# A change to a kernel

A Trainium2 kernel in raw Bass. Each change is traced through the code before it is run; then its result is given, and at the end why.

## The inputs

From the reference program:

~~~python
D_MODEL = 1024
BATCH = 1
SEQ = 512
DEPTH = 1
RET_HEADS = 4
RET_DK = 128
RET_DV = 128
RET_WIDTH = RET_HEADS * RET_DV
RET_CHUNK = 128
ROPE_BASE = 10000.0
DIFF_HEADS = 4
DIFF_DK = 64
DIFF_DV = 128
DIFF_WIDTH = DIFF_HEADS * DIFF_DV
Q_BLOCK = 128
MIX_WIDTH = RET_WIDTH + DIFF_WIDTH
COL_SIZES = (RET_HEADS * RET_DK, RET_HEADS * RET_DK, RET_WIDTH, RET_WIDTH,
             DIFF_HEADS * 2 * DIFF_DK, DIFF_HEADS * 2 * DIFF_DK, DIFF_WIDTH)
IN_COLS = sum(COL_SIZES)
COL_SPLITS = tuple(int(s) for s in np.cumsum(COL_SIZES)[:-1])
PEER_HEADS = 8
PEER_N_KEYS = 128
PEER_N_EXPERTS = PEER_N_KEYS * PEER_N_KEYS
PEER_D_QUERY = 256
PEER_D_HALF = PEER_D_QUERY // 2
PEER_TOPK = 16
PEER_TOKEN_CHUNK = 128
DEEPNORM_ALPHA = (2.0 * DEPTH) ** 0.25
DEEPNORM_BETA = (8.0 * DEPTH) ** -0.25
LN_EPS = 1e-5
kernel_name = "hymba_retnet_diffattn_peer_deepnorm"
_drawn_inputs = setup_inputs
def setup_inputs(seed: int = 0) -> dict:
    key = jax.random.key(seed)
    ks = jax.random.split(key, 24)
    nrm = lambda k, shape, s: jax.random.normal(k, shape, jnp.float32) * s
    L = DEPTH
    beta = DEEPNORM_BETA
    col_scale = jnp.concatenate([
        jnp.full((COL_SIZES[0] + COL_SIZES[1],), 1.0),
        jnp.full((COL_SIZES[2],), beta),
        jnp.full((COL_SIZES[3] + COL_SIZES[4] + COL_SIZES[5],), 1.0),
        jnp.full((COL_SIZES[6],), beta),
    ]).astype(jnp.float32)
    w_in = nrm(ks[1], (L, D_MODEL, IN_COLS), D_MODEL ** -0.5) * col_scale
    return {
        "x": nrm(ks[0], (BATCH, SEQ, D_MODEL), 1.0),
        "w_in": w_in,
        "ret_gn_g": 1.0 + nrm(ks[2], (L, RET_WIDTH), 0.02),
        "ret_gn_b": nrm(ks[3], (L, RET_WIDTH), 0.02),
        "diff_lambda_q1": nrm(ks[4], (L, DIFF_DK), 0.1),
        "diff_lambda_k1": nrm(ks[5], (L, DIFF_DK), 0.1),
        "diff_lambda_q2": nrm(ks[6], (L, DIFF_DK), 0.1),
        "diff_lambda_k2": nrm(ks[7], (L, DIFF_DK), 0.1),
        "diff_subln_g": 1.0 + nrm(ks[8], (L, DIFF_WIDTH), 0.02),
        "w_out": nrm(ks[9], (L, MIX_WIDTH, D_MODEL), MIX_WIDTH ** -0.5 * beta),
        "ln1_g": 1.0 + nrm(ks[10], (L, D_MODEL), 0.02),
        "ln1_b": nrm(ks[11], (L, D_MODEL), 0.02),
        "peer_w_query": nrm(ks[12], (L, D_MODEL, PEER_HEADS * PEER_D_QUERY), D_MODEL ** -0.5),
        "peer_sub_keys": nrm(ks[13], (L, PEER_HEADS, 2, PEER_N_KEYS, PEER_D_HALF), PEER_D_HALF ** -0.5),
        "peer_u": nrm(ks[14], (L, PEER_N_EXPERTS, D_MODEL), D_MODEL ** -0.5),
        "peer_v": nrm(ks[15], (L, PEER_N_EXPERTS, D_MODEL), beta),
        "ln2_g": 1.0 + nrm(ks[16], (L, D_MODEL), 0.02),
        "ln2_b": nrm(ks[17], (L, D_MODEL), 0.02),
    }
def setup_inputs(seed=0):
    import zlib
    import numpy as np
    out = dict(_drawn_inputs(seed))
    spreads = {}
    factors = {'ret_gn_g': 3.17, 'ret_gn_b': 3.066, 'diff_subln_g': 2.763, 'ln2_g': 2.856, 'ln2_b': 2.874}
    for name, (base, spread) in spreads.items():
        noise = np.random.default_rng([zlib.crc32(name.encode()), seed]).standard_normal(out[name].shape)
        drawn = base * np.exp(spread * noise) if base else spread * noise
        out[name] = __import__('jax').numpy.asarray(drawn.astype(out[name].dtype))
    for name, factor in factors.items():
        out[name] = (out[name] * factor).astype(out[name].dtype)
    return out
~~~

## The kernel

This version passes the check below. Parts that the changes do not touch are left out, as marked.

~~~python
import concourse.bass as bass
from concourse import mybir
from contextlib import ExitStack
fp32 = mybir.dt.float32
i32 = mybir.dt.int32
u32 = mybir.dt.uint32
ALU = mybir.AluOpType
ACT = mybir.ActivationFunctionType
AX = mybir.AxisListType
P = 128
S = 512
D = 1024
KD = D // P
NB = S // P
H = 4
HW = 512
DK = 64
HC = 16
PH = 8
TOPK = 16
E = PH * TOPK
ALPHA = 2.0 ** 0.25
LAMBDA_INIT = 0.8 - 0.6
EPS = 1e-5
LOWEST = -3.0e38
MASKED = -1.0e30
WAVES = [[0], [1, 2, 3]]
NW = 2
RING = 8
HALF = RING // 2
LAG = 40
U_GROUPS = E // RING
V_GROUPS = (E - LAG) // RING
MIXED = (NB - 1) * E // HALF
TAIL = LAG // RING
AT_V, AT_MIXED = U_GROUPS, U_GROUPS + V_GROUPS
AT_TAIL = AT_MIXED + MIXED
QUARTER = E // 4
PERIOD = QUARTER // HALF
PE_SLOTS = [3, 5, 7]
DVE_SLOT = 1
DVE_TAIL = [r for r in range(RING) if r not in PE_SLOTS]
RQ, RK, RV, RG, DQ, DKK, DV = range(7)
WIN, WOUT, WQ = 7, 2, 4
PER_WAVE = WIN + WOUT + WQ
def proj_fills():
    out = []
    for w, blocks in enumerate(WAVES):
        for g in range(WIN):
            if g in (DQ, DKK):
                out += [(w, g, h, "act") for h in (range(H) if w else [None])]
            else:
                out += [(w, g, b, "dve" if g in (RQ, RK, RG) else "act") for b in blocks]
    return out
FILLS = proj_fills()
def takes(n, who):
    return sum(f[3] == who for f in FILLS[:n])
def rots(n):
    return sum(f[1] in (RQ, RK) for f in FILLS[:n])
def gates(n):
    return sum(f[1] == RG for f in FILLS[:n])
def tiles_before(b):
    return b * (b + 1) // 2
def turn_of(b):
    return (b * E - (E - LAG)) // HALF
def build(nc, x, xT, w_in, ret_gn_g, ret_gn_b, lq1, lk1, lq2, lk2, subln_g, w_out, ln1_g, ln1_b,
          w_query, keysT, peer_u, peer_v, ln2_g, ln2_b, decay, rope, ident_in, mask_in, decay_far, out):
    ctx = ExitStack()
    with ctx:
        def sb(name, shape, dt=fp32):
            return ctx.enter_context(nc.sbuf_tensor(name, shape, dt))
        def sem(name):
            return ctx.enter_context(nc.semaphore(name))
# ... lines 74 to 88 left out
        ident = sb("ident", [P, P])
        mask = sb("mask", [P, P])
        ring = sb("ring", [P, RING, D])
# ... lines 92 to 111 left out
        gate = sb("gate", [P, NB * E])
        diag = sb("diag", [P, 2, len(PE_SLOTS), P])
# ... lines 114 to 129 left out
        W = ctx.enter_context(nc.psum_tensor("W", [P, 4, HW], fp32))
        X = ctx.enter_context(nc.psum_tensor("X", [P, D], fp32))
        ACC = ctx.enter_context(nc.psum_tensor("ACC", [P, D], fp32))
# ... lines 133 to 143 left out
        row_landed = [sem(f"row_landed{i}") for i in range(RING)]
# ... lines 145 to 170 left out
        diag_ready = sem("diag_ready")
        lam_exp_ready = sem("lam_exp_ready")
        diag_tick = sem("diag_slot_checked")
# ... lines 174 to 182 left out
        slot_used = [sem(f"slot_used{i}") for i in range(RING)]
        weights_ready = sem("weights_ready")
        low_added = sem("low_added")
        sum_read = sem("sum_read")
# ... lines 187 to 193 left out
        def wslot(w, i):
            n = w * PER_WAVE + i
            return n % NW, 16 * (n // NW + 1)
        @block.sync
        def _(sp):
            def wait_used(w, i):
                if i < WIN:
                    sp.wait_ge(proj_ready, sum(f[:2] <= (w, i) for f in FILLS))
                elif i < WIN + WOUT:
                    sp.wait_ge(mixer_ready, 2 * WAVES[w][-1] + i - WIN + 1)
                else:
                    s = i - WIN - WOUT
                    sp.wait_ge(query_ready, (4 + 4 * (s + 1)) if w else s + 1)
            def load_w(w, i):
                n = w * PER_WAVE + i
                if n >= NW:
                    wait_used(*divmod(n - NW, PER_WAVE))
                if i < WIN:
                    src = w_in[:, i * HW:(i + 1) * HW]
                elif i < WIN + WOUT:
                    src = w_out[:, (i - WIN) * HW:(i - WIN + 1) * HW]
                else:
                    j = i - WIN - WOUT
                    src = w_query[:, j * HW:(j + 1) * HW]
                src = src.rearrange("(k p) n -> p k n", p=P)
                sp.dma_start(wt[:, n % NW, :, :], src).then_inc(w_landed[n % NW], 16)
            xT_k = xT.rearrange("(k p) t -> p k t", p=P)
            x_b = x.rearrange("(b p) d -> p b d", p=P)
            sp.dma_start(actT[:, :, 0:P], xT_k[:, :, 0:P]).then_inc(xT_landed, 16)
            load_w(0, 0)
            sp.dma_start(rp[:], rope.rearrange("c (b p) n -> p c b n", p=P)).then_inc(rope_landed, 16)
            sp.dma_start(ident[:], ident_in).then_inc(rope_landed, 16)
            for i in range(1, WIN):
                load_w(0, i)
            for i, v in enumerate((lq1, lk1, lq2, lk2)):
                sp.dma_start(lam_in[:, i, :], v.partition_broadcast(P)).then_inc(lam_landed, 16)
            sp.dma_start(mask[:], mask_in).then_inc(tabs_landed, 16)
            sp.dma_start(dec[:], decay).then_inc(tabs_landed, 16)
            for i, v in enumerate((ret_gn_g, ret_gn_b, subln_g)):
                sp.dma_start(gn[:, i, :], v.partition_broadcast(P)).then_inc(tabs_landed, 16)
            load_w(0, WIN)
            sp.dma_start(xs[:, 0, :], x_b[:, 0, :]).then_inc(x_landed, 16)
            load_w(0, WIN + 1)
            for i, v in enumerate((ln1_g, ln1_b)):
                sp.dma_start(lng[:, i, :], v.partition_broadcast(P)).then_inc(ln1_landed, 16)
            sp.dma_start(keys[:], keysT).then_inc(keys_landed, 16)
            load_w(0, WIN + WOUT)
            sp.dma_start(actT[:, :, P:S], xT_k[:, :, P:S]).then_inc(xT_rest_landed, 16)
            load_w(0, WIN + WOUT + 1)
            sp.dma_start(xs[:, 1:NB, :], x_b[:, 1:NB, :]).then_inc(x_rest_landed, 16)
            for i in range(WIN + WOUT + 2, PER_WAVE):
                load_w(0, i)
            for i in range(PER_WAVE):
                load_w(1, i)
            sp.wait_ge(x1_ready, NB)
            for i, v in enumerate((ln2_g, ln2_b)):
                sp.dma_start(lng[:, i, :], v.partition_broadcast(P)).then_inc(ln2_landed, 16)
            for b in range(NB):
                sp.wait_ge(block_done, b + 1)
                sp.dma_start(out[b * P:(b + 1) * P, :], xs[:, b, :]).then_inc(stored, 16)
            sp.wait_ge(stored, 16 * NB)
        @block.gpsimd
        def _(pool):
            nc.gpsimd.iota(iota_i[:], pattern=[[1, TOPK]], base=0, channel_multiplier=0).then_inc(iota_ready, 1)
            for r in range(RING):
                nc.gpsimd.sem_inc(slot_used[r], 1)
            def fetch(table, r, half, c, n):
                pool.wait_ge(slot_used[r], n + 1)
                nc.gpsimd.sem_inc(staged_tick, 1)
                pool.indirect_dma_start(
                    out=ring[:, r, :], out_offset=None, in_=table,
                    in_offset=bass.IndirectOffsetOnAxis(ap=stage[:, half, c:c + 1], axis=0),
                ).then_inc(row_landed[r], 16)
            def one_table(table, first, n, half, staged_before):
                nc.gpsimd.tensor_copy(stage[:, half, :], idx[:, bass.ds(first, RING)]).then_inc(staged, 1)
                pool.wait_ge(staged, staged_before + 1)
                for r in range(RING):
                    fetch(table, r, half, r, n)
            def both_tables(first_u, first_v, n, half, staged_before):
                nc.gpsimd.tensor_copy(stage[:, half, 0:HALF], idx[:, bass.ds(first_u, HALF)]).then_inc(staged, 1)
                nc.gpsimd.tensor_copy(stage[:, half, HALF:RING], idx[:, bass.ds(first_v, HALF)]).then_inc(staged, 1)
                pool.wait_ge(staged, staged_before + 2)
                for r in range(RING):
                    fetch(peer_v if r % 2 else peer_u, r, half, r // 2 + HALF * (r % 2), n)
            per = QUARTER // RING
            with pool.Fori(0, 4) as quarter:
                pool.wait_ge(experts_ready, quarter + 1)
                for j in range(per):
                    n = quarter * per + j
                    one_table(peer_u, quarter * QUARTER + j * RING, n, j % 2, n)
            for i in range(V_GROUPS):
                n = AT_V + i
                one_table(peer_v, i * RING, n, n % 2, n)
            with pool.Fori(0, MIXED // PERIOD) as quarter:
                pool.wait_ge(experts_ready, quarter + 5)
                for j in range(PERIOD):
                    both_tables(quarter * QUARTER + (E + j * HALF), quarter * QUARTER + (E - LAG + j * HALF),
                                quarter * PERIOD + (AT_MIXED + j), (AT_MIXED + j) % 2,
                                quarter * (2 * PERIOD) + (AT_MIXED + 2 * j))
            for i in range(TAIL):
                n = AT_TAIL + i
                one_table(peer_v, NB * E - LAG + i * RING, n, n % 2, AT_MIXED + 2 * MIXED + i)
        @block.tensor
        def _(pe):
            fill = [0]
            def turn(n):
                pe.wait_ge(rot_ready, n + 1)
                if n:
                    pe.wait_ge(rot_taken, n)
                for h in range(H):
                    last = nc.tensor.transpose(W[:, 3, h * P:(h + 1) * P], work[:, h * P:(h + 1) * P], ident[:])
                last.then_inc(rot_turned, 1)
            def project(w, blocks):
                toks = slice(blocks[0] * P, (blocks[-1] + 1) * P)
                n_tok = len(blocks) * P
                turned = 0
                for g in range(WIN):
                    slot, landed = wslot(w, g)
                    pe.wait_ge(w_landed[slot], landed)
                    wide_tile = g in (DQ, DKK)
                    parts = (range(H) if w else [None]) if wide_tile else blocks
                    for part in parts:
                        n = fill[0]
                        assert FILLS[n][:3] == (w, g, part)
                        if n >= 3:
                            who = FILLS[n - 3][3]
                            pe.wait_ge(proj_taken_act if who == "act" else proj_taken_dve, takes(n - 2, who))
                        bank = W[:, n % 3, :]
                        if not wide_tile:
                            for k in range(KD):
                                last = nc.tensor.matmul(bank, actT[:, k, part * P:(part + 1) * P],
                                                        wt[:, slot, k, :], start=(k == 0), stop=(k == KD - 1))
                        else:
                            for h in (range(H) if part is None else [part]):
                                at = h * P if part is None else 0
                                for k in range(KD):
                                    last = nc.tensor.matmul(bank[:, at:at + n_tok], wt[:, slot, k, h * P:(h + 1) * P],
                                                            actT[:, k, toks], start=(k == 0), stop=(k == KD - 1))
                        last.then_inc(proj_ready, 1)
                        fill[0] += 1
                        if n and FILLS[n - 1][0] == w and FILLS[n - 1][1] in (RQ, RK):
                            turn(rots(n) - 1)
                return
            def retention(w, b):
                q = b - WAVES[w][0]
                for jb in range(b + 1):
                    n = tiles_before(b) + jb
                    if jb < 2:
                        if b in (0, 1):
                            pe.wait_ge(proj_taken_act, takes(fill[0], "act"))
                            pe.wait_ge(proj_taken_dve, takes(fill[0], "dve"))
                            pe.wait_ge(rot_taken, rots(fill[0]))
# ... lines 346 to 361 left out
            def diff(w, b):
                q = b - WAVES[w][0]
                keys_n = (b + 1) * P
                def score(h):
                    if h:
                        pe.wait_ge(exps_ready, H * b + h)
                    for c in range(2):
                        last = nc.tensor.matmul(W[:, c, 0:keys_n], dqT[c * DK:(c + 1) * DK, h, q * P:(q + 1) * P],
                                                dkT[c * DK:(c + 1) * DK, h, 0:keys_n], start=True, stop=True)
                    last.then_inc(diff_scored, 1)
                score(0)
                for h in range(H):
                    if h < H - 1:
                        score(h + 1)
                    n = H * b + h
                    pe.wait_ge(a_ready, n + 1)
                    if n and h:
                        pe.wait_ge(a_taken, n)
                    for kb in range(b + 1):
                        last = nc.tensor.transpose(W[:, 3, kb * P:(kb + 1) * P], probs[:, 0, kb * P:(kb + 1) * P], ident[:])
                    last.then_inc(a_turned, 1)
                    pe.wait_ge(a_taken, n + 1)
# ... lines 384 to 389 left out
            def mixer_out(w, b):
                pe.wait_ge(mix_ready, b + 1)
                for half in range(2):
                    for k in range(4):
                        c = 4 * half + k
                        last = nc.tensor.transpose(W[:, half, k * P:(k + 1) * P], work[:, c * P:(c + 1) * P], ident[:])
                    last.then_inc(mix_turned, 1)
                pe.wait_ge(mix_taken, 2 * (b + 1))
                for half in range(2):
                    slot, landed = wslot(w, WIN + half)
                    pe.wait_ge(w_landed[slot], landed)
                    for k in range(KD):
                        last = nc.tensor.matmul(W[:, 2 + half, :], mixT[:, k, :], wt[:, slot, k, :],
                                                start=(k == 0), stop=(k == KD - 1))
                    last.then_inc(mixer_ready, 1)
                pe.wait_ge(x1_ready, b + 1)
                for half in range(2):
                    for k in range(4):
                        c = 4 * half + k
                        last = nc.tensor.transpose(W[:, half, k * P:(k + 1) * P], xs[:, b, c * P:(c + 1) * P], ident[:])
                    last.then_inc(x1_turned, 1)
            def query(w, blocks):
                n_tok = len(blocks) * P
                toks = slice(blocks[0] * P, (blocks[-1] + 1) * P)
                pe.wait_ge(x1_taken, 2 * (blocks[-1] + 1))
                pe.wait_ge(keys_landed, 16)
                fq = 16 if w else 4
                for s in range(WQ):
                    slot, landed = wslot(w, WIN + WOUT + s)
                    pe.wait_ge(w_landed[slot], landed)
                    for i in range(4):
                        n = (4 + 4 * s + i) if w else s
                        if (w or i == 0) and n - (4 if w else 0) >= 2:
                            pe.wait_ge(query_taken, n - 1)
                        dst = W[:, 2 + n % 2, 0:n_tok] if w else W[:, 2 + n % 2, i * P:(i + 1) * P]
                        for k in range(KD):
                            last = nc.tensor.matmul(dst, wt[:, slot, k, i * P:(i + 1) * P], actT[:, k, toks],
                                                    start=(k == 0), stop=(k == KD - 1))
                        if w or i == 3:
                            last.then_inc(query_ready, 1)
                    pe.wait_ge(query_taken, (4 + 4 * (s + 1)) if w else s + 1)
                    for j in range(len(blocks)):
                        n = (4 if w else 0) + s * len(blocks) + j
                        if n - (4 if w else 0) >= 2:
                            pe.wait_ge(scores_stored, n - 1)
                        for i in range(4):
                            last = nc.tensor.matmul(W[:, n % 2, i * P:(i + 1) * P], qq[:, i, j * P:(j + 1) * P],
                                                    keys[:, 4 * s + i, :], start=True, stop=True)
                        last.then_inc(keys_scored, 1)
            def add_rows(b):
                def group(n, odd, diags, start=False, stop=False):
                    for m, r in enumerate(PE_SLOTS):
                        pe.wait_ge(row_landed[r], n * 16 + 16)
                        pe.wait_ge(diag_ready, diags + (m + 1))
                        for half in range(2):
                            last = nc.tensor.matmul(
                                ACC[:, half * HW:(half + 1) * HW], diag[:, odd, m, :], ring[:, r, half * HW:(half + 1) * HW],
                                start=start and m == 0, stop=stop and m == len(PE_SLOTS) - 1)
                        last.then_inc(slot_used[r], 1)
                k = len(PE_SLOTS)
                lo = max(turn_of(b), 0)
                hi = turn_of(b + 1) if b < NB - 1 else MIXED + TAIL
                if b:
                    pe.wait_ge(sum_read, b)
                group(AT_MIXED + lo, (AT_MIXED + lo) % 2, lo * k, start=True)
                pairs = (hi - lo - 2) // 2
                with pe.Fori(0, pairs) as i:
                    for j in range(2):
                        at = lo + 1 + j
                        group(i * 2 + (AT_MIXED + at), (AT_MIXED + at) % 2, i * (2 * k) + at * k)
                for at in range(lo + 1 + 2 * pairs, hi):
                    group(AT_MIXED + at, (AT_MIXED + at) % 2, at * k, stop=at == hi - 1)
            pe.wait_ge(xT_landed, 16)
            pe.wait_ge(rope_landed, 32)
            for w, blocks in enumerate(WAVES):
                if w:
                    pe.wait_ge(scores_stored, 4)
                    pe.wait_ge(xT_rest_landed, 16)
                project(w, blocks)
                for b in blocks:
                    retention(w, b)
                    diff(w, b)
                    mixer_out(w, b)
                query(w, blocks)
            for b in range(NB):
                add_rows(b)
        @block.scalar
        def _(act):
            fill = [0]
            def take_rotated(w):
                n = rotated[0]
                f = [f for f in FILLS if f[1] in (RQ, RK)][n]
                act.wait_ge(rot_turned, n + 1)
                b = f[2]
                q = b - WAVES[w][0]
                dst = qT[:, :, q * P:(q + 1) * P] if f[1] == RQ else kT[:, :, b * P:(b + 1) * P]
                nc.scalar.activation(dst, W[:, 3, :].rearrange("p (h t) -> p h t", h=H), ACT.Copy).then_inc(rot_taken, 1)
                rotated[0] += 1
            rotated = [0]
            def project(w, blocks):
                n_tok = len(blocks) * P
                toks = slice(blocks[0] * P, (blocks[-1] + 1) * P)
                for f in [f for f in FILLS if f[0] == w]:
                    n = fill[0]
                    g, part = f[1], f[2]
                    bank = W[:, n % 3, :]
                    if g == RG:
                        act.wait_ge(proj_ready, n + 1)
                        act.wait_ge(rot_ready, rots(n))
                        act.wait_ge(proj_taken_dve, takes(n, "dve"))
                        nc.scalar.activation(work[:, HW:2 * HW], bank, ACT.Tanh, scale=0.5).then_inc(tanh_ready, 1)
                    elif g not in (RQ, RK):
                        act.wait_ge(proj_ready, n + 1)
                        if g == RV:
                            dst, src = rv[:, part, :], bank
                        elif g == DV:
                            dst, src = dv[:, part, :], bank
                        elif part is None:
                            src = bank.rearrange("p (h t) -> p h t", h=H)
                            dst = dqT[:, :, 0:P] if g == DQ else dkT[:, :, 0:P]
                        else:
                            src = bank[:, 0:n_tok]
                            dst = dqT[:, part, :] if g == DQ else dkT[:, part, toks]
                        nc.scalar.activation(dst, src, ACT.Copy).then_inc(proj_taken_act, 1)
                    fill[0] += 1
                    if n and FILLS[n - 1][0] == w and FILLS[n - 1][1] in (RQ, RK):
                        take_rotated(w)
            def attention(w, b):
                keys_n = (b + 1) * P
                for h in range(H):
                    n = H * b + h
                    act.wait_ge(max_ready, n + 1)
                    if h:
                        act.wait_ge(a_turned, n)
                    for c in range(2):
                        last = nc.scalar.activation(probs[:, c, 0:keys_n], W[:, c, 0:keys_n], ACT.Exp,
                                                    bias=nmax[:, c:c + 1], scale=DK ** -0.5, accum_out=zsum[:, c:c + 1])
                    last.then_inc(exps_ready, 1)
                    act.wait_ge(a_turned, n + 1)
                    nc.scalar.activation(aT[:, 0:keys_n], W[:, 3, 0:keys_n], ACT.Copy).then_inc(a_taken, 1)
                act.wait_ge(diff_mixed, b + 1)
                for h in range(H):
                    last = nc.scalar.activation(probs[:, 1, h * P:(h + 1) * P], W[:, 2, h * P:(h + 1) * P], ACT.Square,
                                                accum_out=ssq[:, h:h + 1])
                last.then_inc(squares_ready, 1)
                for half in range(2):
                    act.wait_ge(mix_turned, 2 * b + half + 1)
                    nc.scalar.activation(mixT[:, 4 * half:4 * half + 4, :],
                                         W[:, half, :].rearrange("p (k t) -> p k t", k=4), ACT.Copy).then_inc(mix_taken, 1)
                for half in range(2):
                    act.wait_ge(x1_turned, 2 * b + half + 1)
                    nc.scalar.activation(actT[:, 4 * half:4 * half + 4, b * P:(b + 1) * P],
                                         W[:, half, :].rearrange("p (k t) -> p k t", k=4), ACT.Copy).then_inc(x1_taken, 1)
            def query(w, blocks):
                n_tok = len(blocks) * P
                for n in range(4, 20) if w else range(4):
                    act.wait_ge(query_ready, n + 1)
                    if w and n % 4 == 0 and n > 4:
                        act.wait_ge(keys_scored, 4 + (n // 4 - 1) * 3)
                    if not w and n:
                        act.wait_ge(keys_scored, n)
                    src = W[:, 2 + n % 2, :]
                    if w:
                        dst, src = qq[:, n % 4, 0:n_tok], src[:, 0:n_tok]
                    else:
                        dst, src = qq[:, :, 0:P], src.rearrange("p (i t) -> p i t", i=4)
                    nc.scalar.activation(dst, src, ACT.Copy).then_inc(query_taken, 1)
                    if not w or n % 4 == 3:
                        s = n // 4 - 1 if w else n
                        for j, b in enumerate(blocks):
                            m = (4 + 3 * s if w else s) + j
                            act.wait_ge(keys_scored, m + 1)
                            nc.scalar.activation(scores[b][:, s * HW:(s + 1) * HW], W[:, m % 2, :],
                                                 ACT.Copy).then_inc(scores_stored, 1)
            def token_to_psum(b):
                act.wait_ge(x1_ready, b + 1)
                if b:
                    last_dot(b * 4 - 1)
                for half in range(2):
                    last = nc.scalar.activation(X[:, half * HW:(half + 1) * HW], xs[:, b, half * HW:(half + 1) * HW],
                                                ACT.Copy)
                last.then_inc(token_in_psum, 1)
            def last_dot(q):
                if q < 4:
                    act.wait_ge(slot_used[RING - 1], (q + 1) * QUARTER // RING + 1)
                else:
                    act.wait_ge(slot_used[RING - 2], AT_MIXED + (q - 3) * PERIOD + 1)
            def gelu(lo, hi):
                cols = slice(lo * QUARTER, hi * QUARTER)
                act.wait_ge(experts_ready, hi)
                nc.scalar.activation(gate[:, cols], gate[:, cols], ACT.Exp).then_inc(gate_exp_ready, 1)
                last_dot(hi - 1)
                nc.scalar.activation(hid[:, cols], hid[:, cols], ACT.Gelu).then_inc(gelu_ready, 1)
            def diagonals(n, odd, weight):
                for m, r in enumerate(PE_SLOTS):
                    act.wait_ge(slot_used[r], n)
                    nc.scalar.sem_inc(diag_tick, 1)
                    nc.scalar.activation(diag[:, odd, m, :], ident[:], ACT.Copy,
                                         scale=gate[:, bass.ds(weight(r), 1)]).then_inc(diag_ready, 1)
            def mixed_diagonals(lo, hi):
                per = 2 if hi > lo + 1 else 1
                with act.Fori(0, (hi - lo) // per) as i:
                    for j in range(per):
                        at = lo + j
                        diagonals(i * per + (AT_MIXED + at), (AT_MIXED + at) % 2,
                                  lambda r: i * (per * HALF) + (E - LAG + at * HALF + r // 2))
            project(0, WAVES[0])
            act.wait_ge(lam_dots_ready, 1)
            nc.scalar.activation(lam[:, 2:4], lam[:, 0:2], ACT.Exp).then_inc(lam_exp_ready, 1)
            attention(0, 0)
            token_to_psum(0)
            query(0, WAVES[0])
            project(1, WAVES[1])
            attention(1, 1)
            gelu(0, 4)
            token_to_psum(1)
            attention(1, 2)
            attention(1, 3)
            query(1, WAVES[1])
            for q in range(4, 4 * NB):
                first = (q - 4) * PERIOD
                if q == 4:
                    act.wait_ge(weights_ready, 1)
                elif q % 4 == 0:
                    token_to_psum(q // 4)
                mixed_diagonals(first, first + 1)
                if q > 4:
                    gelu(q - 1, q)
                mixed_diagonals(first + 1, first + 2)
                if q > 4:
                    act.wait_ge(weights_ready, q - 3)
                mixed_diagonals(first + 2, first + PERIOD)
            gelu(4 * NB - 1, 4 * NB)
            for i in range(TAIL):
                if i == 1:
                    act.wait_ge(weights_ready, 4 * NB - 3)
                diagonals(AT_TAIL + i, (AT_TAIL + i) % 2, lambda r: NB * E - LAG + i * RING + r)
        @block.vector
        def _(dve):
            steps = [0]
            def link(ins):
                steps[0] += 1
                ins.then_inc(dve_step, 1)
                dve.wait_ge(dve_step, steps[0])
            def links(made):
                for ins in made:
                    steps[0] += 1
                    ins.then_inc(dve_step, 1)
                dve.wait_ge(dve_step, steps[0])
            TT = nc.vector.tensor_tensor
            TS = nc.vector.tensor_scalar
            STT = nc.vector.scalar_tensor_tensor
            def dot(r, n, e):
                dve.wait_ge(row_landed[r], n * 16 + 16)
                STT(out=ring[:, r, :], in0=ring[:, r, :], scalar=1.0, in1=X[:], op0=ALU.mult, op1=ALU.mult,
                    accum_out=hid[:, bass.ds(e, 1)]).then_inc(slot_used[r], 1)
            def dots(lo, hi):
                if lo == 0:
                    dve.wait_ge(token_in_psum, 1)
                def group(i, rows):
                    for r in rows:
                        dot(r, i, i * RING + r)
                by_halves(lo, hi, range(RING), group)
            def by_halves(lo, hi, rows, group):
                if lo % 2 == 0 and hi - lo >= 8:
                    with dve.Fori(0, (hi - lo) // 2) as i:
                        group(i + lo // 2, rows)
                    lo = hi - (hi - lo) % 2
                for k in range(lo, hi):
                    group(k // 2, [r for r in rows if r // HALF == k % 2])
            def add_halves(b, r, n, e, added, last_slot, last_count):
                w = gate[:, bass.ds(e, 1)]
                dve.wait_ge(row_landed[r], n * 16 + 16)
                if not (isinstance(added, int) and added == 0):
                    dve.wait_ge(low_added, added)
                STT(out=xs[:, b, 0:HW], in0=ring[:, r, 0:HW], scalar=w, in1=xs[:, b, 0:HW],
                    op0=ALU.mult, op1=ALU.add).then_inc(low_added, 1)
                dve.wait_ge(slot_used[last_slot], last_count)
                STT(out=xs[:, b, HW:D], in0=ring[:, r, HW:D], scalar=w, in1=xs[:, b, HW:D],
                    op0=ALU.mult, op1=ALU.add).then_inc(slot_used[r], 1)
            def sums(lo, hi):
                def group(i, rows):
                    for r in rows:
                        n = i + AT_V
                        add_halves(0, r, n, i * RING + r, i * RING + r,
                                   (r - 1) % RING, n + 2 if r else n + 1)
                by_halves(lo, hi, range(RING), group)
            def mixed(b, lo, hi):
                with dve.Fori(0, hi - lo) as i:
                    n = i + (AT_MIXED + lo)
                    for r in range(0, DVE_SLOT, 2):
                        dot(r, n, i * HALF + (E + lo * HALF + r // 2))
                    r = DVE_SLOT
                    dve.wait_ge(row_landed[r], n * 16 + 16)
                    dve.wait_ge(slot_used[r], n + 1)
                    STT(out=xs[:, b, :], in0=ring[:, r, :], scalar=gate[:, bass.ds(i * HALF + (E - LAG + lo * HALF + r // 2), 1)],
                        in1=xs[:, b, :], op0=ALU.mult, op1=ALU.add).then_inc(slot_used[r], 1)
                    for r in range(DVE_SLOT + 1, RING, 2):
                        dot(r, n, i * HALF + (E + lo * HALF + r // 2))
            def tail(lo, hi):
                for i in range(lo, hi):
                    n = AT_TAIL + i
                    for m, r in enumerate(DVE_TAIL):
                        last = DVE_TAIL[m - 1] if m or i else DVE_SLOT
                        added = V_GROUPS * RING + i * len(DVE_TAIL) + m
                        add_halves(NB - 1, r, n, NB * E - LAG + i * RING + r, added, last, n + 2 if m else n + 1)
            def weights(lo, hi):
                cols = slice(lo * QUARTER, hi * QUARTER)
                calls = max(hi - 3, 1)
                dve.wait_ge(gate_exp_ready, calls)
                heads = (hi - lo) * 2
                g = gate[:, cols].rearrange("p (h k) -> p h k", h=heads)
                link(nc.vector.reduce_sum(gsum[:, 0:heads], g, AX.X))
                link(nc.vector.reciprocal(gsum[:, 0:heads], gsum[:, 0:heads]))
                link(TT(out=g, in0=g, in1=gsum[:, 0:heads].unsqueeze(2).to_broadcast([P, heads, TOPK]), op=ALU.mult))
                dve.wait_ge(gelu_ready, calls)
                TT(out=gate[:, cols], in0=gate[:, cols], in1=hid[:, cols], op=ALU.mult).then_inc(weights_ready, 1)
                dve.wait_ge(weights_ready, calls)
            def residual(b):
                link(TS(xs[:, b, :], xs[:, b, :], ALPHA, None, ALU.mult))
# ... lines 710 to 717 left out
            def normalise(b, src, gain_bias):
# ... lines 719 to 723 left out
                link(TT(out=xs[:, b, :], in0=xs[:, b, :], in1=gain_bias[:, 0, :], op=ALU.mult))
                return TT(out=xs[:, b, :], in0=xs[:, b, :], in1=gain_bias[:, 1, :], op=ALU.add)
            def join_sums(b):
                if b < NB - 1:
                    n, slots = AT_MIXED + turn_of(b + 1), (DVE_SLOT, PE_SLOTS[-1])
                else:
                    n, slots = AT_TAIL + TAIL, (DVE_TAIL[-1], PE_SLOTS[-1])
                for r in slots:
                    dve.wait_ge(slot_used[r], n + 1)
                TT(out=xs[:, b, :], in0=xs[:, b, :], in1=ACC[:], op=ALU.add).then_inc(sum_read, 1)
                dve.wait_ge(sum_read, b + 1)
            def finish(b):
                dve.wait_ge(ln2_landed, 32)
                normalise(b, xs[:, b, :], lng).then_inc(block_done, 1)
            proj = [f for f in enumerate(FILLS)]
            def rotary(n):
                b = FILLS[n][2]
# ... lines 741 to 760 left out
            def fills_of(w, g):
                return [n for n, f in enumerate(FILLS) if f[0] == w and f[1] == g]
# ... lines 763 to 844 left out
            def best_experts(b, s):
                at = b * E + s * QUARTER
                link(nc.vector.tensor_copy(half_f[:], best_i[:]))
                i_f = half_f[:].rearrange("p (h c) k -> p h c k", c=2)
                onehot = cand[:].rearrange("p (e a) -> p e a", a=TOPK)
                pick = cand[:].rearrange("p (h k a) -> p h k a", h=2, k=TOPK)
                n = 2 * TOPK
                halves = ((ALU.logical_shift_right, 4), (ALU.bitwise_and, 15))
                links([TS(pos_u[:, c, :], top_p[:], arg, None, op) for c, (op, arg) in enumerate(halves)])
                link(nc.vector.tensor_copy(pos_f[:], pos_u[:]))
                for c in range(2):
                    link(TT(out=onehot, in0=pos_f[:, c, :].unsqueeze(2).to_broadcast([P, n, TOPK]),
                            in1=iota_f[:].unsqueeze(1).to_broadcast([P, n, TOPK]), op=ALU.is_equal))
                    link(TT(out=pick, in0=pick, in1=i_f[:, :, c, :].unsqueeze(2).to_broadcast([P, 2, TOPK, TOPK]),
                            op=ALU.mult))
                    link(nc.vector.reduce_sum(sel[:, c, :], onehot, AX.X))
                link(TT(out=gate[:, at:at + n].rearrange("p (h k) -> p h k", h=2), in0=top_v[:],
                        in1=top_v[:, :, 0:1].to_broadcast([P, 2, TOPK]), op=ALU.subtract))
                STT(out=idx[:, at:at + n], in0=sel[:, 0, :], scalar=float(P), in1=sel[:, 1, :],
                    op0=ALU.mult, op1=ALU.add).then_inc(experts_ready, 1)
# ... lines 865 to 938 left out
            best_keys(1, 0)
            sums(17, 19)
            best_pairs()
            sums(19, 21)
            best_experts(1, 0)
            sums(21, 22)
            dve.wait_ge(slot_used[RING - 1], AT_MIXED + 1)
            for q in range(4, 4 * NB):
                b, s = divmod(q + 1, 4)
                first = (q - 4) * PERIOD
                if q % 4 == 0:
                    dve.wait_ge(token_in_psum, q // 4 + 1)
                b_sum = (q * QUARTER - LAG) // E
                mixed(b_sum, first, first + 1)
                if q > 4:
# ... lines 954 to 959 left out
                for i, step in enumerate((lambda: best_keys(b, s), best_pairs, lambda: best_experts(b, s))):
# ... lines 961 to 963 left out
                    if i == 1 and q % 4 == 1:
                        finish(q // 4 - 1)
            dve.wait_ge(slot_used[DVE_SLOT], AT_TAIL + 1)
            tail(0, 1)
            weights(4 * NB - 1, 4 * NB)
# ... lines 969 to 985 left out
INPUTS = ["x", "xT", "w_in", "ret_gn_g", "ret_gn_b", "diff_lambda_q1", "diff_lambda_k1", "diff_lambda_q2",
          "diff_lambda_k2", "diff_subln_g", "w_out", "ln1_g", "ln1_b", "peer_w_query", "keysT", "peer_u",
          "peer_v", "ln2_g", "ln2_b", "decay", "rope", "ident_in", "mask_in"]
def kernel(**inputs):
# ... lines 990 to 999 left out
    for name in INPUTS:
        a = np.ascontiguousarray(given[name])
        arrays[name] = a
        aps.append(nc.dram_tensor(name, a.shape, mybir.dt.from_np(a.dtype), kind="ExternalInput").ap())
    out = nc.dram_tensor("out", (S, D), fp32, kind="ExternalOutput").ap()
# ... lines 1005 to 1008 left out
~~~

## The check

Each version is built for the chip and then run in the instruction-level simulator with its race detector on. The run must end, and the outputs must be finite and agree with the reference within bounds. A version can fail by a data race, a semaphore race, a deadlock, NaN or inf, wrong values, a read of memory that it has not written, or a refusal by the build. The simulator fills memory that was never written with NaN and refuses most reads of bytes that still belong to an earlier tile.

## Change 1, to the kernel above

~~~diff
--- before.py
+++ after.py
@@ -35,11 +35,14 @@
 TAIL = LAG // RING
 AT_V, AT_MIXED = U_GROUPS, U_GROUPS + V_GROUPS
 AT_TAIL = AT_MIXED + MIXED
+BESIDE_MIXER = [1, 1, 1, 1, 1, 3]
+BESIDE_QUERY = [0, 1, 1, 0] + [1] * 11 + [0]
+PE_BESIDE = 2 * sum(BESIDE_MIXER) + sum(BESIDE_QUERY)
 QUARTER = E // 4
 PERIOD = QUARTER // HALF
 PE_SLOTS = [3, 5, 7]
 DVE_SLOT = 1
-DVE_TAIL = [r for r in range(RING) if r not in PE_SLOTS]
+DVE_SLOTS = [r for r in range(RING) if r not in PE_SLOTS]
 RQ, RK, RV, RG, DQ, DKK, DV = range(7)
 WIN, WOUT, WQ = 7, 2, 4
 PER_WAVE = WIN + WOUT + WQ
@@ -61,6 +64,14 @@
     return sum(f[1] == RG for f in FILLS[:n])
 def tiles_before(b):
     return b * (b + 1) // 2
+def beside_mixer(b, step):
+    before = (b - 2) * sum(BESIDE_MIXER) + sum(BESIDE_MIXER[:step])
+    return range(before, before + BESIDE_MIXER[step]) if b > 1 else []
+def beside_query(t):
+    before = 2 * sum(BESIDE_MIXER) + sum(BESIDE_QUERY[:t])
+    return range(before, before + BESIDE_QUERY[t])
+def pe_slots(k):
+    return [r for r in PE_SLOTS if r // HALF == k % 2]
 def turn_of(b):
     return (b * E - (E - LAG)) // HALF
 def build(nc, x, xT, w_in, ret_gn_g, ret_gn_b, lq1, lk1, lq2, lk2, subln_g, w_out, ln1_g, ln1_b,
@@ -296,6 +307,34 @@
         @block.tensor
         def _(pe):
             fill = [0]
+            def add_rows(n, odd, diags, slots=PE_SLOTS, start=False, stop=False):
+                for r in slots:
+                    m = PE_SLOTS.index(r)
+                    pe.wait_ge(row_landed[r], n * 16 + 16)
+                    pe.wait_ge(diag_ready, diags + (m + 1))
+                    for half in range(2):
+                        last = nc.tensor.matmul(
+                            ACC[:, half * HW:(half + 1) * HW], diag[:, odd, m, :], ring[:, r, half * HW:(half + 1) * HW],
+                            start=start and m == 0, stop=stop and m == len(PE_SLOTS) - 1)
+                    last.then_inc(slot_used[r], 1)
+            def beside(halves):
+                for k in halves:
+                    add_rows(AT_V + k // 2, (AT_V + k // 2) % 2, k // 2 * len(PE_SLOTS), pe_slots(k), start=k < 2)
+            def add_block(b):
+                lo = AT_MIXED + turn_of(b) if b else AT_V + PE_BESIDE // 2
+                hi = AT_MIXED + turn_of(b + 1) if b < NB - 1 else AT_TAIL + TAIL
+                made = len(PE_SLOTS)
+                if b:
+                    pe.wait_ge(sum_read, b)
+                    add_rows(lo, lo % 2, (lo - AT_V) * made, start=True)
+                    lo += 1
+                pairs = (hi - lo - 1) // 2
+                with pe.Fori(0, pairs) as i:
+                    for j in range(2):
+                        n = lo + j
+                        add_rows(i * 2 + n, n % 2, i * (2 * made) + (n - AT_V) * made)
+                for n in range(lo + 2 * pairs, hi):
+                    add_rows(n, n % 2, (n - AT_V) * made, stop=n == hi - 1)
             def turn(n):
                 pe.wait_ge(rot_ready, n + 1)
                 if n:
@@ -373,6 +412,7 @@
                 for h in range(H):
                     if h < H - 1:
                         score(h + 1)
+                    beside(beside_mixer(b, 1 + h))
                     n = H * b + h
                     pe.wait_ge(a_ready, n + 1)
                     if n and h:
@@ -402,6 +442,7 @@
                         last = nc.tensor.matmul(W[:, 2 + half, :], mixT[:, k, :], wt[:, slot, k, :],
                                                 start=(k == 0), stop=(k == KD - 1))
                     last.then_inc(mixer_ready, 1)
+                beside(beside_mixer(b, 1 + H))
                 pe.wait_ge(x1_ready, b + 1)
                 for half in range(2):
                     for k in range(4):
@@ -427,6 +468,8 @@
                                                     start=(k == 0), stop=(k == KD - 1))
                         if w or i == 3:
                             last.then_inc(query_ready, 1)
+                        if w and i < 3:
+                            beside(beside_query(4 * s + i))
                     pe.wait_ge(query_taken, (4 + 4 * (s + 1)) if w else s + 1)
                     for j in range(len(blocks)):
                         n = (4 if w else 0) + s * len(blocks) + j
@@ -436,29 +479,8 @@
                             last = nc.tensor.matmul(W[:, n % 2, i * P:(i + 1) * P], qq[:, i, j * P:(j + 1) * P],
                                                     keys[:, 4 * s + i, :], start=True, stop=True)
                         last.then_inc(keys_scored, 1)
-            def add_rows(b):
-                def group(n, odd, diags, start=False, stop=False):
-                    for m, r in enumerate(PE_SLOTS):
-                        pe.wait_ge(row_landed[r], n * 16 + 16)
-                        pe.wait_ge(diag_ready, diags + (m + 1))
-                        for half in range(2):
-                            last = nc.tensor.matmul(
-                                ACC[:, half * HW:(half + 1) * HW], diag[:, odd, m, :], ring[:, r, half * HW:(half + 1) * HW],
-                                start=start and m == 0, stop=stop and m == len(PE_SLOTS) - 1)
-                        last.then_inc(slot_used[r], 1)
-                k = len(PE_SLOTS)
-                lo = max(turn_of(b), 0)
-                hi = turn_of(b + 1) if b < NB - 1 else MIXED + TAIL
-                if b:
-                    pe.wait_ge(sum_read, b)
-                group(AT_MIXED + lo, (AT_MIXED + lo) % 2, lo * k, start=True)
-                pairs = (hi - lo - 2) // 2
-                with pe.Fori(0, pairs) as i:
-                    for j in range(2):
-                        at = lo + 1 + j
-                        group(i * 2 + (AT_MIXED + at), (AT_MIXED + at) % 2, i * (2 * k) + at * k)
-                for at in range(lo + 1 + 2 * pairs, hi):
-                    group(AT_MIXED + at, (AT_MIXED + at) % 2, at * k, stop=at == hi - 1)
+                    if w:
+                        beside(beside_query(4 * s + 3))
             pe.wait_ge(xT_landed, 16)
             pe.wait_ge(rope_landed, 32)
             for w, blocks in enumerate(WAVES):
@@ -468,11 +490,12 @@
                 project(w, blocks)
                 for b in blocks:
                     retention(w, b)
+                    beside(beside_mixer(b, 0))
                     diff(w, b)
                     mixer_out(w, b)
                 query(w, blocks)
             for b in range(NB):
-                add_rows(b)
+                add_block(b)
         @block.scalar
         def _(act):
             fill = [0]
@@ -514,8 +537,32 @@
                     fill[0] += 1
                     if n and FILLS[n - 1][0] == w and FILLS[n - 1][1] in (RQ, RK):
                         take_rotated(w)
+            def diagonals(n, odd, weight, slots=PE_SLOTS):
+                for r in slots:
+                    m = PE_SLOTS.index(r)
+                    act.wait_ge(slot_used[r], n)
+                    nc.scalar.sem_inc(diag_tick, 1)
+                    nc.scalar.activation(diag[:, odd, m, :], ident[:], ACT.Copy,
+                                         scale=gate[:, bass.ds(weight(r), 1)]).then_inc(diag_ready, 1)
+            def beside(halves):
+                for k in halves:
+                    n = AT_V + k // 2
+                    if n < AT_MIXED:
+                        diagonals(n, n % 2, lambda r: (n - AT_V) * RING + r, pe_slots(k))
+                    else:
+                        diagonals(n, n % 2, lambda r: E - LAG + (n - AT_MIXED) * HALF + r // 2, pe_slots(k))
+            def mixed_diagonals(lo, hi):
+                per = 2 if hi > lo + 1 else 1
+                with act.Fori(0, (hi - lo) // per) as i:
+                    for j in range(per):
+                        at = lo + j
+                        diagonals(i * per + (AT_MIXED + at), (AT_MIXED + at) % 2,
+                                  lambda r: i * (per * HALF) + (E - LAG + at * HALF + r // 2))
             def attention(w, b):
                 keys_n = (b + 1) * P
+                if b == 2:
+                    act.wait_ge(weights_ready, 1)
+                beside(beside_mixer(b, 0))
                 for h in range(H):
                     n = H * b + h
                     act.wait_ge(max_ready, n + 1)
@@ -525,6 +572,7 @@
                         last = nc.scalar.activation(probs[:, c, 0:keys_n], W[:, c, 0:keys_n], ACT.Exp,
                                                     bias=nmax[:, c:c + 1], scale=DK ** -0.5, accum_out=zsum[:, c:c + 1])
                     last.then_inc(exps_ready, 1)
+                    beside(beside_mixer(b, 1 + h))
                     act.wait_ge(a_turned, n + 1)
                     nc.scalar.activation(aT[:, 0:keys_n], W[:, 3, 0:keys_n], ACT.Copy).then_inc(a_taken, 1)
                 act.wait_ge(diff_mixed, b + 1)
@@ -532,6 +580,7 @@
                     last = nc.scalar.activation(probs[:, 1, h * P:(h + 1) * P], W[:, 2, h * P:(h + 1) * P], ACT.Square,
                                                 accum_out=ssq[:, h:h + 1])
                 last.then_inc(squares_ready, 1)
+                beside(beside_mixer(b, 1 + H))
                 for half in range(2):
                     act.wait_ge(mix_turned, 2 * b + half + 1)
                     nc.scalar.activation(mixT[:, 4 * half:4 * half + 4, :],
@@ -554,6 +603,8 @@
                     else:
                         dst, src = qq[:, :, 0:P], src.rearrange("p (i t) -> p i t", i=4)
                     nc.scalar.activation(dst, src, ACT.Copy).then_inc(query_taken, 1)
+                    if w:
+                        beside(beside_query(n - 4))
                     if not w or n % 4 == 3:
                         s = n // 4 - 1 if w else n
                         for j, b in enumerate(blocks):
@@ -580,19 +631,6 @@
                 nc.scalar.activation(gate[:, cols], gate[:, cols], ACT.Exp).then_inc(gate_exp_ready, 1)
                 last_dot(hi - 1)
                 nc.scalar.activation(hid[:, cols], hid[:, cols], ACT.Gelu).then_inc(gelu_ready, 1)
-            def diagonals(n, odd, weight):
-                for m, r in enumerate(PE_SLOTS):
-                    act.wait_ge(slot_used[r], n)
-                    nc.scalar.sem_inc(diag_tick, 1)
-                    nc.scalar.activation(diag[:, odd, m, :], ident[:], ACT.Copy,
-                                         scale=gate[:, bass.ds(weight(r), 1)]).then_inc(diag_ready, 1)
-            def mixed_diagonals(lo, hi):
-                per = 2 if hi > lo + 1 else 1
-                with act.Fori(0, (hi - lo) // per) as i:
-                    for j in range(per):
-                        at = lo + j
-                        diagonals(i * per + (AT_MIXED + at), (AT_MIXED + at) % 2,
-                                  lambda r: i * (per * HALF) + (E - LAG + at * HALF + r // 2))
             project(0, WAVES[0])
             act.wait_ge(lam_dots_ready, 1)
             nc.scalar.activation(lam[:, 2:4], lam[:, 0:2], ACT.Exp).then_inc(lam_exp_ready, 1)
@@ -609,15 +647,14 @@
             for q in range(4, 4 * NB):
                 first = (q - 4) * PERIOD
                 if q == 4:
-                    act.wait_ge(weights_ready, 1)
-                elif q % 4 == 0:
+                    mixed_diagonals(PE_BESIDE // 2 - V_GROUPS, PERIOD)
+                    continue
+                if q % 4 == 0:
                     token_to_psum(q // 4)
                 mixed_diagonals(first, first + 1)
-                if q > 4:
-                    gelu(q - 1, q)
+                gelu(q - 1, q)
                 mixed_diagonals(first + 1, first + 2)
-                if q > 4:
-                    act.wait_ge(weights_ready, q - 3)
+                act.wait_ge(weights_ready, q - 3)
                 mixed_diagonals(first + 2, first + PERIOD)
             gelu(4 * NB - 1, 4 * NB)
             for i in range(TAIL):
@@ -671,9 +708,10 @@
                 def group(i, rows):
                     for r in rows:
                         n = i + AT_V
-                        add_halves(0, r, n, i * RING + r, i * RING + r,
-                                   (r - 1) % RING, n + 2 if r else n + 1)
-                by_halves(lo, hi, range(RING), group)
+                        m = DVE_SLOTS.index(r)
+                        add_halves(0, r, n, i * RING + r, i * len(DVE_SLOTS) + m,
+                                   DVE_SLOTS[m - 1], n + 2 if m else n + 1)
+                by_halves(lo, hi, DVE_SLOTS, group)
             def mixed(b, lo, hi):
                 with dve.Fori(0, hi - lo) as i:
                     n = i + (AT_MIXED + lo)
@@ -689,9 +727,9 @@
             def tail(lo, hi):
                 for i in range(lo, hi):
                     n = AT_TAIL + i
-                    for m, r in enumerate(DVE_TAIL):
-                        last = DVE_TAIL[m - 1] if m or i else DVE_SLOT
-                        added = V_GROUPS * RING + i * len(DVE_TAIL) + m
+                    for m, r in enumerate(DVE_SLOTS):
+                        last = DVE_SLOTS[m - 1] if m or i else DVE_SLOT
+                        added = (V_GROUPS + i) * len(DVE_SLOTS) + m
                         add_halves(NB - 1, r, n, NB * E - LAG + i * RING + r, added, last, n + 2 if m else n + 1)
             def weights(lo, hi):
                 cols = slice(lo * QUARTER, hi * QUARTER)
@@ -727,7 +765,7 @@
                 if b < NB - 1:
                     n, slots = AT_MIXED + turn_of(b + 1), (DVE_SLOT, PE_SLOTS[-1])
                 else:
-                    n, slots = AT_TAIL + TAIL, (DVE_TAIL[-1], PE_SLOTS[-1])
+                    n, slots = AT_TAIL + TAIL, (DVE_SLOTS[-1], PE_SLOTS[-1])
                 for r in slots:
                     dve.wait_ge(slot_used[r], n + 1)
                 TT(out=xs[:, b, :], in0=xs[:, b, :], in1=ACC[:], op=ALU.add).then_inc(sum_read, 1)
@@ -942,7 +980,7 @@
             sums(19, 21)
             best_experts(1, 0)
             sums(21, 22)
-            dve.wait_ge(slot_used[RING - 1], AT_MIXED + 1)
+            dve.wait_ge(slot_used[DVE_SLOTS[-1]], AT_MIXED + 1)
             for q in range(4, 4 * NB):
                 b, s = divmod(q + 1, 4)
                 first = (q - 4) * PERIOD
~~~

### Trace

1. The hunks, in order.
- Constants: adds `BESIDE_MIXER`, `BESIDE_QUERY`, `PE_BESIDE`; `DVE_TAIL` becomes `DVE_SLOTS`.
- Helpers `beside_mixer`, `beside_query`, `pe_slots`: hand out half-groups of ring slots.
- PE: `add_rows` takes a group and slots; `beside` and `add_block` are new. Touches ACC, diag, ring, `row_landed`, `diag_ready`, `slot_used`.
- PE calls of `beside` in diff, mixer_out, query and the block loop; the old `add_rows(b)` goes.
- ACT: `diagonals` gains `slots` and moves up; `beside` is called in attention and query; a `weights_ready` wait is added at b == 2.
- ACT final loop: q == 4 becomes `mixed_diagonals(PE_BESIDE // 2 - V_GROUPS, PERIOD)`.
- DVE: `sums` covers only slots 0, 1, 2, 4, 6; `tail` and the final slot wait are renumbered, and `join_sums` only takes the new name `DVE_SLOTS`.

2. Constants. E = 128, U_GROUPS = 16, V_GROUPS = 88/8 = 11, MIXED = 96, TAIL = 5. AT_V = 16, AT_MIXED = 27, AT_TAIL = 123, PERIOD = 8. DVE_SLOTS = [0, 1, 2, 4, 6]. `turn_of(1)` = (128 - 88)/4 = 10.

3. DVE `sums`. Is the `low_added` count right? Each group makes five increments, and `added = i * len(DVE_SLOTS) + m` names exactly those before it. Group 16, m = 0 waits `slot_used[6] >= 17`, met after the last U dot; m = 1 waits `slot_used[0] >= 18`, met by the preceding high half. `tail` starts at 55 = 11*5. These counts close.

4. First accumulations. Half k = 0 is n = 16, slots [3]: m = 0 and `start=k < 2`, so both ACC banks start there. Half 1 is slots [5, 7], m = 1 and 2, so `start and m == 0` is false and they accumulate. The Trainium skill's PSUM page says a start clears the written bits of the bank it hits; the interleaved matmuls write W, which is other banks, so the group in ACC survives them. `diag_ready` waits for half 0 and half 1 are 1, 2, 3, which ACT produces in the same order.

5. Does PE wait for a row that DVE cannot free? Half 17 (t = 2) consumes slots 5 and 7 of n = 24. Half 22 is at t = 8: n = 27, slot 3. Its fetch needs `experts_ready >= 5`, from `best_experts(1, 0)`, whose scores come from s = 0, ahead of t = 8. The sums up to 21 need PE slots only through half 17, issued before the s = 0 scores. Half 24 (n = 28) needs DVE's first mixed group, which follows. No cycle appears in the printed order; the DVE lines placing earlier sums are left out.

6. How many halves are handed out? BESIDE_MIXER sums to 8, used for b = 2 and b = 3: 16 halves, 0 to 15. BESIDE_QUERY has 16 entries: 0+1+1+0, eleven ones, 0, summing to 13. `PE_BESIDE` = 29, an odd number. ACT calls `beside_query(n - 4)` for t = 0..15; PE calls 4s+i for i < 3 and 4s+3, the same set. So both engines make halves 0 to 28.

7. The last half. At t = 14, `before` = 16 + 12 = 28, range(28, 29). For k = 28, n = 16 + 14 = 30 and `pe_slots(28)` is [3]. ACT writes diag[:, 0, 0] as increment 14*3 + 1 = 43; PE adds slot 3 of group 30 and raises `slot_used[3]` to 1 + 30 + 1 = 32.

8. Where do the blocks resume? `lo = AT_V + PE_BESIDE // 2` = 16 + 14 = 30. pairs = (37 - 30 - 1)//2 = 3, so the loop covers n = 30..35 and the remainder is n = 36. `add_rows(30, ...)` uses the default `slots=PE_SLOTS`, so slot 3 of group 30 is taken a second time. ACT agrees with this: `mixed_diagonals(14 - 11, 8)` starts at `at` = 3, n = 30, again all three slots. Group 30's slot 3 therefore enters ACC twice. Is there a skip elsewhere that cancels it? Halves 26 and 27 cover n = 29 completely, and no line starts at slot 5; nothing cancels it.

9. Are the repeated accesses ordered? ACT's repeat writes diag[:, 0, 0] as increment 44, then slots 5 and 7 as 45 and 46. PE's repeat waits `diag_ready >= (30 - 16) * 3 + 1` = 43, which half 28 already met. PE may thus read diag[:, 0, 0] while ACT rewrites it. ACT's write waits only for `slot_used[3] >= 30`, also past. Against half 28's own read, ACT is safe: it waits for `query_ready` 20, raised by a later matmul, and the Trainium skill's TensorE page states that matmuls complete in program order. The second read has no such line. ACT reaches the rewrite after the final scores are stored, PE reaches its read after issuing the last score matmuls, and neither waits for the other.

10. The offset persists. For n = 30 slot 5 PE waits 44, while its diagonal is 45; slot 7 waits 45, while its diagonal is 46. From then on each PE wait is met one increment before its diagonal exists, so each read of diag can meet ACT's write of the same tile.

11. The ring as well. Pool's fetch of n = 31 into slot 3 needs `slot_used[3] >= 32`, met by half 28. The gather may write ring[:, 3, :] while PE's repeated n = 30 read, holding only `row_landed[3] >= 496`, is still pending. The DVE frees slots 0 to 2 of group 30 independently of PE, so nothing holds that gather behind PE's read. All further slot 3 fetches run one use early.

12. Remaining places. Moving the `weights_ready` wait ahead of b = 2 keeps block 0's gate weights before the first diagonal, since `gelu(0, 4)` is issued earlier; the first `weights` call covers all four quarters. `slot_used[DVE_SLOTS[-1]]` = slot 6 at 28 means V group 26 finished in slot 6, the last DVE slot, so the first mixed `xs` write follows the last sum. Operands are of the same kinds as before: PE reads SBUF and writes PSUM, ACT reads SBUF.

13. Weighing. The odd count of 29 halves makes slot 3 of group 30 be handled twice. Values would be wrong at the end, but the unordered accesses to diag and ring slot 3 occur long before the outputs exist, and they follow from the wait values on every schedule. No hang is evident, because the counts run ahead of their waits rather than behind. The forecast is that the race detector reports a data race first, on diag between ACT's rewrite and PE's read, or on ring slot 3.

Verdict before the run: it fails with a data race (chance of passing: 4 in 100).

### Result

The version failed with a data race.

~~~text
RaceCondition: Single-core race (core 0)
READ(ring) without proper synchronization with prior op WRITE(ring) that updates row_landed3 to 512, but this READ only waited on row_landed3 >= 496. The prior op is SDMA packets on SWDGE queue 0 (qPoolDynamic) engines 0,1,2,3,4,5,6,7,8,9,10,11,12,13,14,15 (#251 on engine 0).
Prior Instruction I-1105 :  PL DMACopy out=[dt.float32@ring_set+3072:[[8192, 128], [1, 1024]]] in=[dt.float32@peer_v_set:[[1024, 16384], [1, 1024]], dt.int32@stage_set+13:[[16, 128], [1, 1]], R[Pool_last_index_1103]] queue=qPoolDynamic mode=Copy oob_is_err=True cce_op=AluOpType.bypass single_packet=False ant_dge_precooked=False  update:S[row_landed3]+=16
Current Instruction I-2878 :  PE Matmult wait:S[diag_ready]>=R[PE_tmp_2875] out=[dt.float32@ACC_set:[[1024, 128], [1, 512]]] in=[dt.float32@ring_set+3072:[[8192, 128], [1, 512]], dt.float32@diag_set:[[768, 128], [1, 128]]] start_tensor_calc=False stop_tensor_calc=False tile_size=(128, 128) tile_position=(0, 0) 
  Fil
~~~

## Trying a fix

Step 8 found it: `PE_BESIDE` is 29, so slot 3 of group 30 is consumed twice. As step 11 foresaw, half 28 frees the slot, the gather for group 31 raises `row_landed3` to 512, and PE's repeated group 30 read waits only for 496.

~~~diff
--- before.py
+++ after.py
@@ -37,5 +37,5 @@
 AT_TAIL = AT_MIXED + MIXED
 BESIDE_MIXER = [1, 1, 1, 1, 1, 3]
-BESIDE_QUERY = [0, 1, 1, 0] + [1] * 11 + [0]
+BESIDE_QUERY = [0, 1, 1, 0] + [1] * 12
 PE_BESIDE = 2 * sum(BESIDE_MIXER) + sum(BESIDE_QUERY)
 QUARTER = E // 4
~~~

Half 29 takes slots 5 and 7 of group 30, so both engines resume at 31 with `diag_ready` aligned. `mixed_diagonals(4, 8)` makes four groups in pairs; 28 halves would give `(3, 8)` and drop group 34. The new risk is PE waiting at t = 15 for rows behind DVE's group 29, which likely needs only the s = 1 scores, stored by then. Left-out mixer and DVE lines could still hide another fault. Chance of passing: 85 in 100.

The patched version passed the check.

The run confirms the even count: the race is gone and the run ends with correct values; the patched version was not run on a chip. The patch cures the fault and gives up nothing: half 29 joins the work beside the queries. The forecast's doubt about t = 15 was a guess at left-out lines, and the pass shows no hang there. Not mended: `mixed_diagonals` still drops the remainder of an odd range without an error.

## Why change 1 failed

The rule is the code's own count: one `slot_used` increment per use of a slot, since `fetch` takes the next one as leave to refill it. Before the change PE and ACT both took whole groups from `AT_MIXED` on, each slot once. A chip would be harmed: by the code the repeat adds group 30's row a second time, or adds whatever row the early gather has brought.

The trace in hindsight. The forecast was right. Step 8 decided it, with the repeat of slot 3 in group 30, and step 11 reached the reported pair. Steps 10 and 13 are false in part, because step 8 did not count the trips of ACT's loop. `mixed_diagonals(3, 8)` runs (8 - 3) // 2 = 2 trips of two groups, so it makes groups 30 to 33 and skips group 34. The lead of one increment in step 10 therefore ends at group 33: group 34 gets no diagonals, and for slot 3 of group 35 PE waits for 58 while its diagonal is increment 56. Step 13's reason against a hang fails with it: ACT makes 334 increments in all, and PE's last group waits for up to 336, so a run that passed the race could not end. The patched version starts at 4, and its two trips cover groups 31 to 34.

Step 13 left open whether `diag` or `ring` would be reported; the result names `ring`. The `diag` fault of step 9, and of step 10 up to group 33, follows from the code, but no run reported it. The patched version lacks it: ACT's halves make 45 increments, and `add_block(0)` first waits for (31 - 16)*3 + 1 = 46. Step 5 admits its left-out DVE lines; step 12 also rests on an unprinted `weights` call for block 0. The pass of the patched version settles both doubts for the simulator.

To carry over. When work is handed out in half-groups and a later loop resumes at `count // 2`, add up the hand-out lists: an odd count makes a whole-group resume repeat the half already done and lets its ring slot be refilled too early.
